# A change to a kernel

A Trainium2 kernel in Tile for eight cores. Each change is traced through the code before it is run; then its result is given, and at the end why.

## The inputs

From the reference program:

~~~python
D_MODEL = 1024
BATCH = 1
SEQ = 1024
DEPTH = 2
N_META = 16
EXPAND = 2
D_INNER = EXPAND * D_MODEL
BLOCK = 128
ROPE_THETA = 10000.0
EPS = 1e-6
NEG_INF = -1e30
MLA_HEADS = 8
MLA_Q_RANK = 384
MLA_KV_RANK = 256
MLA_NOPE = 128
MLA_ROPE = 64
MLA_QK = MLA_NOPE + MLA_ROPE
MLA_V = 128
MLA_WIDTH = MLA_HEADS * MLA_V
SWA_HEADS = 8
SWA_KV_HEADS = 2
SWA_REP = SWA_HEADS // SWA_KV_HEADS
SWA_HEAD_DIM = 128
SWA_WINDOW = 128
SWA_WIDTH = SWA_HEADS * SWA_HEAD_DIM
SWA_KV_WIDTH = SWA_KV_HEADS * SWA_HEAD_DIM
LRU_WIDTH = D_INNER
LRU_BLOCKS = 16
LRU_BLOCK_DIM = LRU_WIDTH // LRU_BLOCKS
LRU_C = 8.0
CONV_WIDTH = 4
CONV_PAD_LEFT = 2
CONV_PAD_RIGHT = 1
EVEN_SPLITS = (MLA_Q_RANK, MLA_KV_RANK, MLA_ROPE, SWA_WIDTH, SWA_KV_WIDTH, SWA_KV_WIDTH, D_INNER)
EVEN_IN = MLA_Q_RANK + MLA_KV_RANK + MLA_ROPE + SWA_WIDTH + 2 * SWA_KV_WIDTH + D_INNER
ODD_SPLITS = (LRU_WIDTH, D_INNER)
ODD_IN = LRU_WIDTH + D_INNER
N_EVEN = (DEPTH + 1) // 2
N_ODD = DEPTH // 2
~~~

The reference program's inputs, by name, type and shape, before any split over the cores:

~~~text
x: bfloat16 [1, 1024, 1024]
meta_tokens: bfloat16 [16, 1024]
norm_g: bfloat16 [2, 1024]
even_w_in: bfloat16 [1, 1024, 4288]
mla_g_q_lat: bfloat16 [1, 384]
mla_g_kv_lat: bfloat16 [1, 256]
mla_w_uq: bfloat16 [1, 384, 8, 192]
mla_w_ukv: bfloat16 [1, 256, 8, 256]
mla_g_qn: bfloat16 [1, 192]
mla_g_kn: bfloat16 [1, 192]
swa_g_qn: bfloat16 [1, 128]
swa_g_kn: bfloat16 [1, 128]
swa_sink: bfloat16 [1, 8]
even_w_out: bfloat16 [1, 2048, 1024]
odd_w_in: bfloat16 [1, 1024, 4096]
lru_conv_w: bfloat16 [1, 4, 2048]
lru_conv_b: bfloat16 [1, 2048]
lru_w_a: bfloat16 [1, 2, 16, 128, 128]
lru_b_a: bfloat16 [1, 2, 2048]
lru_w_x: bfloat16 [1, 2, 16, 128, 128]
lru_b_x: bfloat16 [1, 2, 2048]
lru_lambda: bfloat16 [1, 2, 2048]
odd_w_out: bfloat16 [1, 2048, 1024]
~~~

## The kernel

This version passes the check below. Parts that the changes do not touch are left out, as marked.

~~~python
import numpy as np
import concourse.bass as bass
from concourse import mybir
from concourse.replica_groups import PhysicalAddress, get_dma_mask_from_physical, logical_to_physical_core_id
BF = mybir.dt.bfloat16
FP = mybir.dt.float32
HF = mybir.dt.float16
ACT = mybir.ActivationFunctionType
ALU = mybir.AluOpType
AX = mybir.AxisListType
W8 = ("core_a", "core_b", "hbm")
GROUPS = [list(range(8))]
T = 1040
EPS = 1e-6
def input_shard_spec():
    return {
        "x": (None, W8, None),
        "mla_w_uq": (None, None, W8, None),
        "mla_w_ukv": (None, None, W8, None),
        "swa_sink": (None, W8),
        "lru_conv_w": (None, None, W8),
        "lru_conv_b": (None, W8),
# ... lines 23 to 30 left out
    def cs(dim):
        inv = (10000.0 ** (-np.arange(0, dim, 2, dtype=np.float32) / dim)).astype(np.float32)
        ang = pos[:, None] * inv[None, :]
        return np.cos(ang).astype(np.float32).T, np.sin(ang).astype(np.float32).T
# ... lines 35 to 69 left out
def kernel(tc, ins, outs):
    nc = tc.nc
    import contextlib
    te, ve, se, gp, sy = nc.tensor, nc.vector, nc.scalar, nc.gpsimd, nc.sync
# ... lines 74 to 79 left out
    def after(dma, ins_):
        tc.add_manual_dep(
            dma.ins, ins_.ins.name,
            mybir.DependencyInfo(mybir.DependencyClass.Sync, mybir.DependencyReason.DATA), reason="pace")
    LNEXP = "natural_log_exp_and_others"
    with contextlib.ExitStack() as es:
        cst = es.enter_context(tc.sbuf_pool(name="cst", bufs=1))
        esp = contextlib.ExitStack()
        psS = esp.enter_context(tc.tile_pool(name="psS", bufs=1, space=bass.MemoryType.PSUM))
        esa = contextlib.ExitStack()
        psA = esa.enter_context(tc.tile_pool(name="psA", bufs=1, space=bass.MemoryType.PSUM))
        def ph(shape=(128, 512), dt=FP, name="h"):
            return psA.tile(list(shape), dt, name=name, tag="h", bufs=6)
        def psw(shape, dt=FP, name="sw"):
            return psS.tile(shape, dt, name=name, tag="sw", bufs=1)
        def psm(shape, dt=FP, name="sm"):
            return psS.tile(shape, dt, name=name, tag="sm", bufs=1)
        es0 = contextlib.ExitStack()
        p0 = es0.enter_context(tc.sbuf_pool(name="p0", bufs=1))
        E = mybir.EngineType
        esm = contextlib.ExitStack()
        esm.enter_context(tc.manual_schedule(engines={E.PE, E.Activation, E.DVE}))
        R_, M_ = slice(0, 1024), slice(1024, 1040)
# ... lines 103 to 105 left out
        xt = cst.tile([128, 1024], BF, name="xt")
        xm = p0.tile([16, 1024], BF, name="xm", tag="th", bufs=2)
        xm2 = cst.tile([2, 1024], BF, name="xm2")
        con = cst.tile([128, con_np.shape[1]], BF, name="con")
        rowsg = cst.tile([16, 128], BF, name="rowsg")
        rows0 = cst.tile([32, 128], BF, name="rows0")
        rows1 = cst.tile([64, 128], BF, name="rows1")
        g0b = p0.tile([128, 1024], BF, name="g0b", tag="qraw")
        wrm = p0.tile([128, 512], BF, name="wrm", tag="warm")
        ve.memset(wrm[:], 0.0)
        ve.memset(rows0[:], 0.0)
        epsc = cst.tile([128, 1], FP, name="epsc")
        ve.memset(epsc[:], EPS)
        epsc2 = cst.tile([1, 1], FP, name="epsc2")
        gp.memset(rows1[:], 0.0)
        sy.dma_start(out=xt[:], in_=ins["x"][0])
        se.dma_start(out=xm[:], in_=ins["meta_tokens"][:, :])
        sy.dma_start(out=con[:, 0:576], in_=con_d[:, 0:576])
        se.dma_start(out=g0b[:], in_=ins["norm_g"][0:1, :].to_broadcast([128, 1024]))
        conh0 = con[:, 0:320].bitcast(HF)
        identh, onesh, perm64 = conh0[:, 0:128], conh0[:, 128:256], conh0[:, 256:320]
# ... lines 127 to 130 left out
        G1 = 8
        GQL, GKL, GKR, SGK, SGQ = 0, 3, 5, 6, 7
        GQN, GQR, GKN = 0, 1, 2
        CW, CB, BA, BX, LAM = 4, 12, 14, 18, 22
        def row0(r, src, n=1, w=128):
            se.dma_start(out=rows0[r:r + n, 0:w], in_=src)
        def row1(r, src, n=1, lo=0, hi=128):
            sy.dma_start(out=rows1[r:r + n, lo:hi], in_=src)
        w_sp = p0.tile([128, 8, 1216], BF, name="w_sp", tag="A")
# ... lines 140 to 143 left out
        w_q = p0.tile([128, 8, 128], BF, name="w_q")
# ... lines 145 to 150 left out
        town = p0.tile([128, 4, 144], HF, name="town")
        sy.dma_start(out=town[:], in_=own_d[bass.ds(pid, 1)].rearrange("o p a f -> (o p) a f"))
        wps = ph(name="wps")
        def warm(n):
            for _ in range(n):
                te.matmul(wps[:], wrm[:, 0:128], wrm[:], start=True, stop=True)
        warm(14)
        def rstd(out, in_, d, tmp):
            p = in_.shape[0]
            se.activation(tmp, in_, ACT.Ln, bias=epsc[0:p, :], scale=1.0 / d)
            se.activation(out, tmp, ACT.Exp, scale=-0.5)
        zst = p0.tile([128, 1], FP, name="zst")
        zr = p0.tile([128, 1], FP, name="zr")
        zl = p0.tile([128, 1], FP, name="zl")
        mst = p0.tile([16, 1], FP, name="mst")
        mrs = p0.tile([16, 1], FP, name="mrs")
        mls = p0.tile([16, 1], FP, name="mls")
        junk = p0.tile([128, 1024], BF, name="junk", tag="mpt", bufs=2)
        junk2 = p0.tile([16, 1024], BF, name="junk2", tag="th", bufs=2)
# ... lines 170 to 174 left out
        zt = p0.tile([128, 1024], HF, name="zt", tag="mpt", bufs=2)
        zsend = p0.tile([128, 8, 128], HF, name="zsend")
        zc = p0.tile([128, 8, 144], HF, name="zc")
# ... lines 178 to 190 left out
        zall = p0.tile([128, 8, 8, 128], HF, name="zall")
        pace = p0.tile([1, 8], FP, name="pace")
        paced = []
        def nosync(a, b):
            tc.add_manual_dep(a.ins, b.ins.name,
                              mybir.DependencyInfo(mybir.DependencyClass.NoSync, mybir.DependencyReason.DATA),
                              reason="issue order")
        def gate_dma(trig):
            n = len(paced)
            m = gp.memset(pace[:, n:n + 1], 0.0)
            nosync(m, trig)
            paced.append(m)
            return m
        def coll(o, i, stream, **kw):
            with tc.collective(replica_groups=GROUPS, shared_outs=[o], sems=1, stream=stream) as cc:
                inc = cc.remote_dma_broadcast_einops(o, i, remote_sem=cc.sems[0], **kw)
                cc.wait_inc(cc.sems[0], inc, acquire=[o])
                return cc.last_trigger
        coll(zall[:], zsend[:], "s0", repeat="R p k f -> S p R k f")
        zm = p0.tile([16, 1024], HF, name="zm", tag="th", bufs=2)
# ... lines 211 to 215 left out
        def ld(o, i, a=None):
            d_ = sy.dma_start(out=o, in_=i)
            after(d_, zcopy if a is None else a)
        wuq = p0.tile([128, 3, 192], BF, name="wuq")
        ld(wuq[:], ins["mla_w_uq"][0, :, 0, :].rearrange("(k p) e -> p k e", p=128))
        wukv = p0.tile([128, 2, 256], BF, name="wukv")
        ld(wukv[:], ins["mla_w_ukv"][0, :, 0, :].rearrange("(k p) e -> p k e", p=128))
        ld(con[:, 576:], con_d[:, 576:])
        w_g = p0.tile([128, 8, 2, 128], BF, name="w_g", tag="wg")
# ... lines 225 to 237 left out
        sink = p0.tile([128, 1], BF, name="sink")
        sy.dma_start(out=sink[:], in_=ins["swa_sink"][0:1, 0:1].to_broadcast([128, 1]))
        SCQ, SKV, SKP, NA = 0, 384, 640, 768
        SKS, SVS, NB = 0, 256, 512
        sndA = p0.tile([128, NA], HF, name="sndA")
        sndB = p0.tile([128, NB], HF, name="sndB")
        met = p0.tile([128, 8, 16], HF, name="met")
        kp2 = p0.tile([128, 2, 144], HF, name="kp2")
        cols0 = cst.tile([128, 32], FP, name="cols0")
# ... lines 247 to 250 left out
        for col, nb in ((0, 3), (384, 2)):
# ... lines 252 to 257 left out
            sq = p0.tile([128, nb, 144], BF, name="sq%d" % nb)
# ... lines 259 to 264 left out
        rs = p0.tile([128, 2, 144], FP, name="lrs")
        rl = p0.tile([128, 2, 144], FP, name="lrl")
        def lat_stats(i, nb, dim):
            for b in range(nb):
                te.matmul(lst[i], onesb, lps[2 * i + 1][:, b], start=b == 0, stop=b == nb - 1)
            rstd(rs[:, i], lst[i], dim, rl[:, i])
        def lat_out(i, nb, off, mb):
            lp = lps[2 * i]
            r3 = rs[:, i:i + 1]
            ve.tensor_tensor(sndA[:, off:off + nb * 128].rearrange("p (b f) -> p b f", b=nb), lp[:, :, 0:128],
                             r3[:, :, 0:128].to_broadcast([128, nb, 128]), ALU.mult)
            return ve.tensor_tensor(met[:, mb:mb + nb], lp[:, :, 128:144],
                                    r3[:, :, 128:144].to_broadcast([128, nb, 16]), ALU.mult)
        lat_stats(0, 3, 384.0)
        psq = p0.tile([64, 144], BF, name="psq")
        se.activation(psq[:], pp[:], ACT.Square)
        lat_stats(1, 2, 256.0)
        pab = p0.tile([64, 2, 144], HF, name="pab")
# ... lines 283 to 296 left out
        latA = p0.tile([128, 8, NA], HF, name="latA")
        acopy = gate_dma(coll(latA[:], sndA[:], "s1", repeat="R p f -> S p R f"))
        ld(w_sp[:, :, 704:1216], win[:, :, 1728:2240], acopy)
        tab = p0.tile([128, 3, T], HF, name="tab", tag="C")
        ld(tab[:], tab_d[:, :, :], acopy)
        wuf = p0.tile([128, 3, 256], HF, name="wuf")
        wkf = p0.tile([128, 2, 256], HF, name="wkf")
# ... lines 304 to 311 left out
        gs = p0.tile([128, 2, T], HF, name="gs")
        def gate(m, c, act=False):
            gb = ph(name="gb")
            for k in range(8):
                te.matmul(gb[:], w_g[:, k, m], zall[:, 4 * c:4 * c + 4, k, :], start=k == 0, stop=k == 7)
            (se.copy if act else ve.tensor_copy)(gs[:, m, c * 512:c * 512 + 512], gb[:])
        def gate_meta():
            gm = ph([128, 2, 16], name="gm")
            for m in range(2):
                for k in range(8):
                    te.matmul(gm[:, m], w_g[:, k, m], zc[:, k, 128:144], start=k == 0, stop=k == 7)
            ve.tensor_copy(gs[:, :, M_], gm[:])
        def silu2(m):
            th = p0.tile([128, T], HF, name="thg", tag="th", bufs=2)
            se.activation(th[:], gs[:, m], ACT.Tanh, scale=0.5)
            ve.scalar_tensor_tensor(gs[:, m], th[:], 1.0, gs[:, m], ALU.add, ALU.mult)
        sqq = p0.tile([128, T], BF, name="sqq", tag="th", bufs=2)
        qraw = p0.tile([128, T], HF, name="qraw", tag="qraw")
# ... lines 330 to 341 left out
        def qstats(out, sqs):
            ve.memset(out[:], 1.0)
            for t in range(9):
                n = 128 if t < 8 else 16
                for i, (s_, pr) in enumerate(sqs):
                    te.matmul(out[0:n, t:t + 1], s_[0:pr, t * 128:t * 128 + n], onesb[0:pr, 0:1],
                              start=i == 0, stop=i == len(sqs) - 1)
        def qscale(nsc, sc, ss, d):
            tmp = p0.tile([128, 9], FP, name="qsl", tag="qsl", bufs=2)
            rstd(sc[:], ss[:], float(d), tmp[:])
            ve.tensor_scalar(nsc[:], sc[:], -float(d) ** -0.5, None, ALU.mult)
            ve.tensor_scalar(sc[:], sc[:], float(d) ** -0.5, None, ALU.mult)
        gate(1, 0)
        gate(1, 1)
        scq = p0.tile([128, 9], FP, name="scq")
        nscq = p0.tile([128, 9], FP, name="nscq")
# ... lines 358 to 360 left out
        cols = cst.tile([128, 64], FP, name="cols")
        rps1 = psm([128, 64], BF, name="rps1")
        te.transpose(rps1[:], rows1[:], identb[0:64, 0:64])
        ve.tensor_copy(cols[:], rps1[:])
        colsg = cst.tile([128, 16], FP, name="colsg")
        rpsg = psm([128, 16], BF, name="rpsg")
        te.transpose(rpsg[:], rowsg[:], identb[0:16, 0:16])
        ve.tensor_copy(colsg[:], rpsg[:])
        mm_ = psm([128, 5, 16], name="mm_")
        CS = (slice(0, 512), slice(512, 1024))
        ksq = p0.tile([128, T], BF, name="ksq", tag="sqt", bufs=2)
        rkb = p0.tile([128, T], FP, name="rkb", tag="D")
        rkl = rkb
        k1T = p0.tile([128, T], HF, name="k1T")
        k2T = p0.tile([128, T], HF, name="k2T")
        q1T = p0.tile([128, T], HF, name="q1T")
        q2T = p0.tile([128, T], HF, name="q2T")
        sq1 = p0.tile([128, T], BF, name="sq1", tag="sqt", bufs=2)
        sq2 = p0.tile([128, T], BF, name="sq2", tag="th", bufs=2)
# ... lines 380 to 391 left out
        def uq(i, co, c):
            pb = ph(name="uq")
            for k in range(3):
                te.matmul(pb[:], wuf[:, k, co:co + 128],
                          latA[:, 4 * c:4 * c + 4, k * 128:k * 128 + 128], start=k == 0, stop=k == 2)
            return pb
        def uqm(i, co):
            for k in range(3):
                te.matmul(mm_[:, i], wuf[:, k, co:co + 128], met[:, k], start=k == 0, stop=k == 2)
# ... lines 401 to 432 left out
        sqk = p0.tile([128, 2, 144], BF, name="sqk")
        se.activation(sqk[:], kp[:], ACT.Square)
        kst = ph([128, 2, 144], name="kst")
        vsm = p0.tile([16, 256], HF, name="vsm")
# ... lines 437 to 440 left out
        krs = p0.tile([128, 2, 144], FP, name="krs")
        krl = p0.tile([128, 2, 144], FP, name="krl")
        rstd(krs[:], kst[:], 128.0, krl[:])
        se.copy(sndB[:, SVS:SVS + 256], np1[:])
        kn_ = p0.tile([128, 2, 144], HF, name="kn_")
        ve.scalar_tensor_tensor(kn_[:], kp[:], cols0[:, SGK:SGK + 1], krs[:], ALU.mult, ALU.mult)
        kab = p0.tile([128, 2, 2, 144], HF, name="kab")
        for q in range(2):
            ve.tensor_tensor(kab[:, q], kn_[:], town[:, q:q + 1, :].to_broadcast([128, 2, 144]), ALU.mult)
        tmg = p0.tile([128, T], HF, name="tmg")
# ... lines 451 to 463 left out
        latB = p0.tile([128, 8, NB], HF, name="latB")
        kcopy = gate_dma(coll(latB[:], sndB[:], "s2", repeat="R p f -> S p R f"))
        w0 = cst.tile([128, 16, 1024], BF, name="w0")
# ... lines 467 to 469 left out
        w1r = cst.tile([128, 8, 4, 128], BF, name="w1r")
# ... lines 471 to 473 left out
        wlr = cst.tile([128, 2, 2, 2, 128], BF, name="wlr")
# ... lines 475 to 477 left out
        w1f = w1r.bitcast(HF) if hasattr(w1r, "bitcast") else w1r[:].bitcast(HF)
# ... lines 479 to 491 left out
        scm = p0.tile([128, 9], FP, name="scm")
        nscm = p0.tile([128, 9], FP, name="nscm")
        qscale(nscm, scm, ssm, 192)
        qab = p0.tile([128, 2, T], HF, name="qab")
        qsT = p0.tile([128, T], HF, name="qsT", tag="qraw")
        for q in range(2):
            ve.tensor_tensor(qab[:, q], qraw[:], tab[:, q], ALU.mult)
        vv = p0.tile([128, 9, 128], HF, name="vv")
        for t0 in (0, 4, 8):
# ... lines 501 to 519 left out
        ksT = p0.tile([128, T], HF, name="ksT")
        vsw = p0.tile([128, 8, 128], HF, name="vsw")
        vsmw = p0.tile([16, 128], HF, name="vsmw")
        ve.tensor_copy(ksT[:, R_].rearrange("p (r f) -> p r f", r=8), latB[:, :, bass.ds(g4 * 128 + SKS, 128)])
        ve.tensor_copy(vsw[:], latB[:, :, bass.ds(g4 * 128 + SVS, 128)])
        ve.tensor_copy(ksT[:, M_], met[:, bass.ds(g4 + 6, 1), :].rearrange("p a f -> p (a f)"))
        ve.tensor_copy(vsmw[:], vsm[:, bass.ds(g4 * 128, 128)])
        spl = cst.tile([128, 4], FP, name="spl")
        ab = cst.tile([128, 4], FP, name="ab")
        bh = cst.tile([128, 8], FP, name="bh")
        ve.tensor_scalar(spl[:], cols[:, LAM:LAM + 4], -1.0, None, ALU.mult)
        ve.tensor_tensor(ab[:], spl[:], cols[:, LAM:LAM + 4], ALU.max)
        se.activation(ab[:], ab[:], ACT.Exp, scale=-1.0)
        se.activation(ab[:], ab[:], ACT.Ln, bias=1.0)
        ve.scalar_tensor_tensor(spl[:], spl[:], 0.0, ab[:], ALU.max, ALU.add)
        ve.tensor_scalar(spl[:], spl[:], -4.0, None, ALU.mult)
        ve.tensor_scalar(bh[:], cols[:, BA:BA + 8], 0.5, None, ALU.mult)
        cdg = cst.tile([128, 8, 128], HF, name="cdg")
        for i in range(8):
            gp.tensor_scalar(cdg[:, i], identh, cols[:, CW + i:CW + i + 1], 1.0, ALU.mult, ALU.mult)
        for k in range(8):
            gp.tensor_scalar(w1f[:, k], w1r[:, k], colsg[:, G1 + k:G1 + k + 1], 1.0, ALU.mult, ALU.mult)
        nsink = p0.tile([128, 1], FP, name="nsink")
        ve.tensor_scalar(nsink[:], sink[:], -1.0, None, ALU.mult)
        ys = [cst.tile([128, 8, 130], BF, name="ys%d" % m) for m in range(2)]
        def epi_a(t0, nt, linv):
            n = 128 if t0 < 8 else 16
            dg = p0.tile([128, 4, 128], HF, name="dg", tag="dg", bufs=2)
            ve.tensor_tensor(dg[0:n, 0:nt, 0:n], identh[0:n, 0:n].unsqueeze(1).to_broadcast([n, nt, n]),
                             linv[0:n, t0:t0 + nt].unsqueeze(2).to_broadcast([n, nt, n]), ALU.mult)
            return dg
        def epi_b(t0, nt, dg, lb):
            n = 128 if t0 < 8 else 16
            te.matmul(lb[:, 0:nt * n], onesh[0:n, :], dg[0:n, 0:nt, 0:n], start=True, stop=True)
        def epi_c(m, t0, nt, o, lb):
            w = nt * (128 if t0 < 8 else 16)
            gl = p0.tile([128, 512], HF, name="gl", tag="gl", bufs=2)
            ve.scalar_tensor_tensor(gl[:, 0:w], lb[:, 0:w], 0.5, gs[:, m, t0 * 128:t0 * 128 + w], ALU.mult, ALU.mult)
            if t0 < 8:
                ve.tensor_tensor(ys[m][:, t0:t0 + nt, 0:128], o.rearrange("p (s f) -> p s f", s=nt),
                                 gl[:, 0:w].rearrange("p (s f) -> p s f", s=nt), ALU.mult)
            else:
                ve.tensor_tensor(ys[m][:, :, 128:130], o.rearrange("p (s f) -> p s f", s=8),
                                 gl[:, 0:16].rearrange("p (s f) -> p s f", s=8), ALU.mult)
        snm = p0.tile([128, 9], FP, name="snm")
        sl_ = p0.tile([128, 9], FP, name="sl_")
        ve.memset(snm[:], 0.0)
        ve.memset(sl_[:], 0.5)
        smr = p0.tile([128, 9], FP, name="smr")
        ssk = p0.tile([128, 9], FP, name="ssk")
        slv = p0.tile([128, 9], FP, name="slv")
        sinkf = p0.tile([128, 1], FP, name="sinkf")
        ve.tensor_copy(sinkf[:], sink[:])
        st = {}
        def kbs_of(t):
            if t == 8:
                return [(0, 0)], 0, 144, 128
            if 0 < t < 7:
                return [(0, t - 1), (128, t + 1), (256, t)], 0, 400, 384
            return [(128, 1 if t == 0 else 6), (256, t)], 128, 400, 384
        def swa_s(t):
            n = 128 if t < 8 else 16
            tc0 = t * 128
            qt = qsT[:, tc0:tc0 + n]
            sc = psw([128, 400], name="sc")
            st["sc", t] = sc
            if t == 8:
                te.matmul(sc[0:n, 0:128], qt, ksT[:, 0:128], start=True, stop=False)
                te.matmul(sc[0:n, 0:128], identb[0:16, 0:16], masks[0:16, 256:384], start=False, stop=True)
                te.matmul(sc[0:n, 128:144], qt, ksT[:, M_], start=True, stop=True)
            else:
                if 0 < t < 7:
                    te.matmul(sc[:, 0:256], qt,
                              ksT[:, R_].rearrange("p (b f) -> p b f", f=128)[:, t - 1:t + 2:2, :],
                              start=True, stop=False)
                    te.matmul(sc[:, 0:256], identb, masks[:, 0:256], start=False, stop=True)
                else:
                    kb = 1 if t == 0 else 6
                    mo = 128 if t == 0 else 0
                    te.matmul(sc[:, 128:256], qt, ksT[:, kb * 128:kb * 128 + 128], start=True, stop=False)
                    te.matmul(sc[:, 128:256], identb, masks[:, mo:mo + 128], start=False, stop=True)
                te.matmul(sc[:, 256:384], qt, ksT[:, tc0:tc0 + 128], start=True, stop=True)
                te.matmul(sc[:, 384:400], qt, ksT[:, M_], start=True, stop=True)
        def swa_max(t):
            n = 128 if t < 8 else 16
            _, lo, hi, _ = kbs_of(t)
            ve.tensor_reduce(smr[0:n, t:t + 1], st["sc", t][0:n, lo:hi], AX.X, ALU.max)
            ve.tensor_scalar(snm[0:n, t:t + 1], smr[0:n, t:t + 1], nscq[0:n, t:t + 1], nsink[0:n, :], ALU.mult, ALU.min)
        def swa_exp(t):
            n = 128 if t < 8 else 16
            _, lo, hi, _ = kbs_of(t)
            pt = p0.tile([128, 400], HF, name="spt", tag="spt", bufs=2)
            st["pt", t] = pt
            se.activation(pt[0:n, lo:hi], st["sc", t][0:n, lo:hi], ACT.Exp, bias=snm[0:n, t:t + 1],
                          scale=scq[0:n, t:t + 1], accum_out=sl_[0:n, t:t + 1])
            se.activation(ssk[0:n, t:t + 1], snm[0:n, t:t + 1], ACT.Exp, bias=sinkf[0:n, :])
        def swa_norm(t):
            n = 128 if t < 8 else 16
            _, lo, hi, _ = kbs_of(t)
            c_ = slice(t, t + 1)
            pt = st["pt", t]
            ve.tensor_tensor(slv[0:n, c_], sl_[0:n, c_], ssk[0:n, c_], ALU.add)
            ve.reciprocal(slv[0:n, c_], slv[0:n, c_])
            ve.tensor_scalar(pt[0:n, lo:hi], pt[0:n, lo:hi], slv[0:n, c_], None, ALU.mult)
        def swa_tr(t):
            n = 128 if t < 8 else 16
            kbs, _, _, mcol = kbs_of(t)
            nk = len(kbs)
            pt = st["pt", t]
            ptp = psm([128, 8, 128], HF, name="ptp")
            st["ptp", t] = ptp
            for i, (co, kb) in enumerate(kbs):
                te.transpose(ptp[:, i, 0:n], pt[0:n, co:co + 128], identh[0:n, 0:n])
            te.transpose(ptp[0:16, 3, 0:n], pt[0:n, mcol:mcol + 16], identh[0:n, 0:n])
            pts = p0.tile([128, 4, 128], HF, name="pts", tag="pts", bufs=2)
            st["pts", t] = pts
            se.copy(pts[:, 0:nk, 0:n], ptp[:, 0:nk, 0:n])
            se.copy(pts[0:16, 3, 0:n], ptp[0:16, 3, 0:n])
        def swa_pv(t):
            n = 128 if t < 8 else 16
            kbs, _, _, _ = kbs_of(t)
            pts = st["pts", t]
            op_ = st["ptp", t][:, 4:6].rearrange("p a f -> p (a f)").bitcast(FP)
            for i, (co, kb) in enumerate(kbs):
                te.matmul(op_[:, 0:n], vsw[:, kb], pts[:, i, 0:n], start=i == 0, stop=False)
            te.matmul(op_[:, 0:n], vsmw[:], pts[0:16, 3, 0:n], start=False, stop=True)
            if t < 8:
                ve.scalar_tensor_tensor(ys[1][:, t, 0:128], op_[:, 0:128], 0.5, gs[:, 1, t * 128:t * 128 + 128],
                                        ALU.mult, ALU.mult)
            else:
                ve.scalar_tensor_tensor(ys[1][:, :, 128:130], op_[:, 0:16].rearrange("p (s f) -> p s f", s=8), 0.5,
                                        gs[:, 1, M_].rearrange("p (s f) -> p s f", s=8), ALU.mult, ALU.mult)
        sms = p0.tile([128, 9, 16], FP, name="sms")
        mxm = p0.tile([128, 9], FP, name="mxm")
        mxr = p0.tile([128, 9], FP, name="mxr")
        nmx = p0.tile([128, 9], FP, name="nmx")
        lsum = p0.tile([128, 3, 9], FP, name="lsum")
        pT = p0.tile([128, 9, T], HF, name="pT", tag="A")
        pm_all = p0.tile([128, 9, 16], HF, name="pm_all")
        ve.memset(nmx[:], 0.0)
        ve.memset(lsum[:], 0.5)
        def mla_meta():
            smm = pmid([128, 9, 16], name="smm")
            for t in range(9):
                n = 128 if t < 8 else 16
                te.matmul(smm[0:n, t], q1T[:, t * 128:t * 128 + n], k1T[:, M_], start=True, stop=False)
                te.matmul(smm[0:n, t], q2T[:, t * 128:t * 128 + n], k2T[:, M_], start=False, stop=True)
            ve.memset(sms[:], 0.0)
            ve.tensor_copy(sms[:, 0:8], smm[:, 0:8])
            ve.tensor_copy(sms[0:16, 8], smm[0:16, 8])
            ve.tensor_reduce(mxm[:], sms[:], AX.X, ALU.max)
            ve.tensor_tensor(sms[:], sms[:], scm[:].unsqueeze(2).to_broadcast([128, 9, 16]), ALU.mult)
        def mla_s(t):
            n = 128 if t < 8 else 16
            ts_ = slice(t * 128, t * 128 + n)
            sb_ = pbig("ms")
            st["sb", t] = sb_
            for c in range(2):
                te.matmul(sb_[0:n, CS[c]], q1T[:, ts_], k1T[:, CS[c]], start=True, stop=False)
            for c in range(2):
                te.matmul(sb_[0:n, CS[c]], q2T[:, ts_], k2T[:, CS[c]], start=False, stop=True)
        def mla_max(t):
            n = 128 if t < 8 else 16
            ve.tensor_reduce(mxr[0:n, t:t + 1], st["sb", t][0:n], AX.X, ALU.max)
            ve.scalar_tensor_tensor(nmx[0:n, t:t + 1], mxr[0:n, t:t + 1], mxm[0:n, t:t + 1], nscm[0:n, t:t + 1],
                                    ALU.max, ALU.mult)
        def mla_exp(t):
            n = 128 if t < 8 else 16
            pt = p0.tile([128, 1024], HF, name="mpt", tag="mpt", bufs=2)
            st["mpt", t] = pt
            se.activation(pt[0:n], st["sb", t][0:n], ACT.Exp, bias=nmx[0:n, t:t + 1], scale=scm[0:n, t:t + 1],
                          accum_out=lsum[0:n, 0, t:t + 1])
        def mla_tr(t):
            n = 128 if t < 8 else 16
            ts_ = slice(t * 128, t * 128 + n)
            tp = pmid([128, 8, 128], HF, name="mtp")
            for kb in range(8):
                te.transpose(tp[:, kb, 0:n], st["mpt", t][0:n, kb * 128:kb * 128 + 128], identh[0:n, 0:n])
            ve.tensor_copy(pT[:, 0:4, ts_], tp[:, 0:4, 0:n])
            st["tp", t] = tp
        def mla_hi(t):
            n = 128 if t < 8 else 16
            se.copy(pT[:, 4:8, t * 128:t * 128 + n], st["tp", t][:, 4:8, 0:n])
        def grp(t0):
            return (16, 1) if t0 == 8 else (128, 2)
        def grp_a(t0):
            n, nt = grp(t0)
            g_ = slice(t0, t0 + nt)
            ve.tensor_tensor(sms[0:n, g_], sms[0:n, g_], nmx[0:n, g_].unsqueeze(2).to_broadcast([n, nt, 16]), ALU.add)
            se.activation(pm_all[0:n, g_], sms[0:n, g_], ACT.Exp)
        def grp_b(t0):
            n, nt = grp(t0)
            w = n * nt
            g_ = slice(t0, t0 + nt)
            cs_ = slice(t0 * 128, t0 * 128 + w)
            tpm = pmid([16, 4, 128], HF, name="tpm")
            for t in range(t0, t0 + nt):
                te.transpose(tpm[:, t - t0, 0:n], pm_all[0:n, t], identh[0:n, 0:n])
            ve.tensor_reduce(lsum[0:n, 1, g_], pm_all[0:n, g_], AX.X, ALU.add)
            ve.tensor_tensor(lsum[0:n, 2, g_], lsum[0:n, 0, g_], lsum[0:n, 1, g_], ALU.add)
            ve.reciprocal(lsum[0:n, 2, g_], lsum[0:n, 2, g_])
            ve.tensor_copy(pT[0:16, 8, cs_].rearrange("p (a f) -> p a f", a=nt), tpm[:, 0:nt, 0:n])
            st["dg", t0] = epi_a(t0, nt, lsum[:, 2])
        def grp_c(t0):
            n, nt = grp(t0)
            w = n * nt
            cs_ = slice(t0 * 128, t0 * 128 + w)
            op_ = pmid([128, 512], name="opm")
            epi_b(t0, nt, st["dg", t0], op_[:, 256:512])
            for kb in range(8):
                te.matmul(op_[:, 0:w], vv[:, kb], pT[:, kb, cs_], start=kb == 0, stop=False)
            te.matmul(op_[:, 0:w], vv[0:16, 8], pT[0:16, 8, cs_], start=False, stop=True)
            epi_c(0, t0, nt, op_[:, 0:w], op_[:, 256:512])
        hps = [None] * 3
        HK = ((0, 3), (3, 3), (6, 2))
        def out_res(g):
            k0, nk = HK[g]
            hp = hps[g]
            first = True
            for k in range(k0, k0 + nk):
                ds_ = slice(k * 128, k * 128 + 128)
                te.matmul(hp[:, k - k0, 0:128], xt[:, ds_], identb, start=first, stop=False, skip_group_check=True)
                first = False
                te.matmul(hp[:, k - k0, 128:130], xm2[:, ds_], identb[0:2, 0:2], start=False, stop=False, skip_group_check=True)
        def out_part(g, m):
            k0, nk = HK[g]
            hp = hps[g]
            for k in range(k0, k0 + nk):
                ds_ = slice(k * 128, k * 128 + 128)
                for r in range(8):
                    te.matmul(hp[:, k - k0], w0[:, m * 8 + r, ds_], yr[m][:, r],
                              start=False, stop=m == 0 and r == 7, skip_group_check=True)
        yr = [cst.tile([128, 8, 130], BF, name="yr%d" % m) for m in range(2)]
        def swa_step(j, m0, m1):
            if 0 < j <= 9:
                swa_pv(j - 1)
            if j < 8:
                swa_s(j + 1)
                swa_max(j + 1)
            m0()
            if j < 9:
                swa_norm(j)
                swa_tr(j)
            m1()
            if j < 8:
                swa_exp(j + 1)
        esa.close()
        esb = contextlib.ExitStack()
        psB = esb.enter_context(tc.tile_pool(name="psB", bufs=1, space=bass.MemoryType.PSUM))
        def pbig(name):
            return psB.tile([128, 1024], FP, name=name, tag="big", bufs=2)
        def pmid(shape, dt=FP, name="mid"):
            return psB.tile(shape, dt, name=name, tag="mid", bufs=2)
        se.preload_act_table(ACT.Tanh)
        order = [8, 0, 1, 2, 3, 4, 5, 6, 7]
        def start0():
            mla_meta()
            mla_s(8)
            mla_max(8)
            silu2(1)
        def start1():
            mla_s(0)
            mla_max(0)
            mla_exp(8)
            silu2(0)
            grp_a(8)
        swa_s(0)
        swa_max(0)
        swa_exp(0)
        swa_step(0, start0, start1)
        for i, t in enumerate(order):
            def m0():
                if i < 8:
                    mla_exp(order[i + 1])
                mla_tr(t)
            def m1():
                if i < 7:
                    mla_s(order[i + 2])
                    mla_max(order[i + 2])
                mla_hi(t)
            swa_step(1 + i, m0, m1)
# ... lines 801 to 808 left out
            if i % 2 == 1 and i < 8:
                grp_a(t)
        coll(yr[1][:], ys[1][:], "s0", rearrange="R p S f -> S p R f")
# ... lines 812 to 814 left out
        grp_c(6)
        coll(yr[0][:], ys[0][:], "s1", rearrange="R p S f -> S p R f")
        out_part(0, 1)
        hps[1] = psm([128, 3, 130], name="hp1")
# ... lines 819 to 823 left out
        psD = esd.enter_context(tc.tile_pool(name="psD", bufs=1, space=bass.MemoryType.PSUM))
        es1 = contextlib.ExitStack()
        p1 = es1.enter_context(tc.sbuf_pool(name="p1", bufs=1))
        hps[2] = psD.tile([128, 3, 130], FP, name="hp2", tag="hp2", bufs=1)
        out_res(2)
        out_part(2, 1)
        hT = p1.tile([128, 8, 130], FP, name="hT")
        hsq = p1.tile([128, 8, 130], BF, name="hsq")
        hss = psD.tile([128, 130], FP, name="hss", tag="hss", bufs=1)
# ... lines 833 to 838 left out
        hrs = p1.tile([128, 130], FP, name="hrs")
        hrl = p1.tile([128, 130], FP, name="hrl")
        rstd(hrs[:], hss[:], 1024.0, hrl[:])
        z1s = [p1.tile([128, 4, 130], HF, name="z1s%d" % h) for h in range(2)]
        z1 = [p1.tile([128, 8, 4, 130], HF, name="z1_%d" % h, tag="z1_%d" % h) for h in range(2)]
# ... lines 844 to 847 left out
        hhi = p1.tile([128, 8, 128], BF, name="hhi")
        hlo = p1.tile([128, 8, 128], BF, name="hlo")
# ... lines 850 to 854 left out
        w2 = p1.tile([128, 16, 1024], BF, name="w2")
# ... lines 856 to 860 left out
        psC = es.enter_context(tc.tile_pool(name="psC", bufs=1, space=bass.MemoryType.PSUM))
        def b3(name):
            return psC.tile([128, 1536], FP, name=name, tag="b3", bufs=2)
        def m1(name, shape=(128, 512)):
            return psC.tile(list(shape), FP, name=name, tag="m1", bufs=2)
        CH = ((0, 512), (512, 1024), (1024, 1040))
        def p1half(b, c, name):
            pb = m1(name)
            for k in range(8):
                te.matmul(pb[:], w1f[:, k, b], z1[k // 4][:, 4 * c:4 * c + 4, k % 4, 0:128], start=k == 0, stop=k == 7)
            return pb
        us = [p1.tile([128, T + 3], HF, name="u%d" % j) for j in range(2)]
        xcs = [p1.tile([128, T], HF, name="xc%d" % j) for j in range(2)]
# ... lines 874 to 876 left out
        def u_half(j, c):
            pb = p1half(j, c, "ub")
            se.copy(us[j][:, 18 + 512 * c:18 + 512 * c + 512], pb[:])
        def u_meta(j):
            pm_ = m1("um", (128, 8, 2))
            for k in range(8):
                te.matmul(pm_[:], w1f[:, k, j], z1[k // 4][:, :, k % 4, 128:130], start=k == 0, stop=k == 7)
            se.copy(us[j][:, 2:18], pm_[:].rearrange("p a f -> p (a f)"))
        def conv(j):
            cb = b3("cb")
            for c0, c1 in CH:
                for tp_ in range(4):
                    te.matmul(cb[:, c0:c1], cdg[:, tp_ * 2 + j], us[j][:, c0 + tp_:c1 + tp_], start=tp_ == 0, stop=tp_ == 3)
            for c0, c1 in ((0, 512), (512, 1040)):
                ve.tensor_scalar(xcs[j][:, c0:c1], cb[:, c0:c1], cols[:, CB + j:CB + j + 1], None, ALU.add)
        ths, as_, hds = {}, {}, {}
        def ri(j, d, q):
            rb = b3("rb")
            for c0, c1 in CH:
                te.matmul(rb[:, c0:c1], wlr[:, q, d, j], xcs[j][:, c0:c1], start=True, stop=True)
            th = p1.tile([128, T], HF, name="thl", tag="thl%d" % q, bufs=2)
            bc = bh[:, q * 4 + d * 2 + j:q * 4 + d * 2 + j + 1]
            se.activation(th[:], rb[:, 0:T], ACT.Tanh, bias=bc, scale=0.5)
            ths[j, d, q] = th
        def ae(j, d):
            sc_ = spl[:, d * 2 + j:d * 2 + j + 1]
            a = p1.tile([128, T], FP, name="a", tag="a", bufs=2)
            se.activation(a[:], ths[j, d, 0][:], ACT.Exp, bias=sc_, scale=sc_)
            ve.tensor_scalar(a[:], a[:], 1.0, None, ALU.min)
            a2 = p1.tile([128, T], FP, name="a2", tag="a2", bufs=2)
            ve.tensor_tensor(a2[:], a[:], a[:], ALU.mult)
            t1 = p1.tile([128, T], HF, name="t1", tag="t1", bufs=2)
            ve.scalar_tensor_tensor(t1[:], ths[j, d, 1][:], 1.0, xcs[j][:], ALU.add, ALU.mult)
            as_[j, d] = a, a2, t1
        def scan(j, d):
            a, a2, t1 = as_[j, d]
            s = p1.tile([128, T], HF, name="s", tag="s", bufs=2)
            se.activation(s[:], a2[:], ACT.Sqrt, bias=0.25, scale=-0.25)
            bb = p1.tile([128, T], HF, name="bb", tag="bb", bufs=2)
            ve.tensor_tensor(bb[:], t1[:], s[:], ALU.mult)
            h_ = p1.tile([128, T], HF, name="h_", tag="h%d" % d, bufs=2)
            if d == 0:
                ve.tensor_tensor_scan(h_[:], a[:], bb[:], 0.0, ALU.mult, ALU.add)
            else:
                ve.tensor_tensor_scan(h_[:, ::-1], a[:, ::-1], bb[:, ::-1], 0.0, ALU.mult, ALU.add)
            hds[j, d] = h_
        ggs = [p1.tile([128, 1024], HF, name="gg%d" % j) for j in range(2)]
        def g1(j, c):
            pb = p1half(2 + j, c, "g1")
            th = p1.tile([128, 512], HF, name="thg", tag="thg", bufs=2)
            se.activation(th[:], pb[:], ACT.Tanh, scale=0.5)
            ve.scalar_tensor_tensor(ggs[j][:, 512 * c:512 * c + 512], th[:], 1.0, pb[:], ALU.add, ALU.mult)
        y1s = [p1.tile([128, 8, 128], BF, name="y1s%d" % j) for j in range(2)]
        y1r = [p1.tile([128, 8, 128], BF, name="y1r%d" % j) for j in range(2)]
        def ysend(j):
            hs = p1.tile([128, 1024], HF, name="hs", tag="hs", bufs=2)
            ve.tensor_tensor(hs[:], hds[j, 0][:, 16:], hds[j, 1][:, 16:], ALU.add)
            ve.scalar_tensor_tensor(y1s[j][:], hs[:].rearrange("p (s f) -> p s f", s=8), 0.5,
                                    ggs[j][:].rearrange("p (s f) -> p s f", s=8), ALU.mult, ALU.mult)
            coll(y1r[j][:], y1s[j][:], "s%d" % j, rearrange="R p S f -> S p R f")
# ... lines 937 to 971 left out
        def fpart(q, j):
            for r in range(8):
                te.matmul(fps[q][:, 0:256], y1r[j][:, r], w2[:, 2 * r + j, q * 256:q * 256 + 256], start=False,
                          stop=j == 1 and r == 7, skip_group_check=True)
# ... lines 976 to 980 left out
        fin = p1.tile([128, 4, 256], BF, name="fin")
        fall = [p1.tile([128, 8, 256], BF, name="fall%d" % q, tag=("z1_0", "z1_1", "a2", "a2")[q],
# ... lines 983 to 1008 left out
~~~

## The check

Each version is built for the chip and then run in the instruction-level simulator with its race detector on. The run must end, and the outputs must be finite and agree with the reference within bounds. A version can fail by a data race, a semaphore race, a deadlock, NaN or inf, wrong values, a read of memory that it has not written, or a refusal by the build. The simulator fills memory that was never written with NaN and refuses most reads of bytes that still belong to an earlier tile. Tile gives a tile its slot at its first write; tiles of one tag take their slots in the order in which the code first writes them, while other ready work may be reordered; a deadlock over slots is found when the kernel is built.

## Change 1, to the kernel above

~~~diff
--- before.py
+++ after.py
@@ -324,7 +324,8 @@
         def silu2(m):
             th = p0.tile([128, T], HF, name="thg", tag="th", bufs=2)
             se.activation(th[:], gs[:, m], ACT.Tanh, scale=0.5)
-            ve.scalar_tensor_tensor(gs[:, m], th[:], 1.0, gs[:, m], ALU.add, ALU.mult)
+            gp.tensor_scalar(th[:], th[:], 1.0, 0.5, ALU.add, ALU.mult)
+            gp.tensor_tensor(gs[:, m], th[:], gs[:, m], ALU.mult)
         sqq = p0.tile([128, T], BF, name="sqq", tag="th", bufs=2)
         qraw = p0.tile([128, T], HF, name="qraw", tag="qraw")
         qm = psm([128, 16], name="qm")
@@ -366,6 +367,16 @@
         rpsg = psm([128, 16], BF, name="rpsg")
         te.transpose(rpsg[:], rowsg[:], identb[0:16, 0:16])
         ve.tensor_copy(colsg[:], rpsg[:])
+        spl = cst.tile([128, 4], FP, name="spl")
+        ab = cst.tile([128, 4], FP, name="ab")
+        bh = cst.tile([128, 8], FP, name="bh")
+        ve.tensor_scalar(spl[:], cols[:, LAM:LAM + 4], -1.0, None, ALU.mult)
+        ve.tensor_tensor(ab[:], spl[:], cols[:, LAM:LAM + 4], ALU.max)
+        se.activation(ab[:], ab[:], ACT.Exp, scale=-1.0)
+        se.activation(ab[:], ab[:], ACT.Ln, bias=1.0)
+        ve.scalar_tensor_tensor(spl[:], spl[:], 0.0, ab[:], ALU.max, ALU.add)
+        ve.tensor_scalar(spl[:], spl[:], -4.0, None, ALU.mult)
+        ve.tensor_scalar(bh[:], cols[:, BA:BA + 8], 0.5, None, ALU.mult)
         mm_ = psm([128, 5, 16], name="mm_")
         CS = (slice(0, 512), slice(512, 1024))
         ksq = p0.tile([128, T], BF, name="ksq", tag="sqt", bufs=2)
@@ -524,43 +535,9 @@
         ve.tensor_copy(vsw[:], latB[:, :, bass.ds(g4 * 128 + SVS, 128)])
         ve.tensor_copy(ksT[:, M_], met[:, bass.ds(g4 + 6, 1), :].rearrange("p a f -> p (a f)"))
         ve.tensor_copy(vsmw[:], vsm[:, bass.ds(g4 * 128, 128)])
-        spl = cst.tile([128, 4], FP, name="spl")
-        ab = cst.tile([128, 4], FP, name="ab")
-        bh = cst.tile([128, 8], FP, name="bh")
-        ve.tensor_scalar(spl[:], cols[:, LAM:LAM + 4], -1.0, None, ALU.mult)
-        ve.tensor_tensor(ab[:], spl[:], cols[:, LAM:LAM + 4], ALU.max)
-        se.activation(ab[:], ab[:], ACT.Exp, scale=-1.0)
-        se.activation(ab[:], ab[:], ACT.Ln, bias=1.0)
-        ve.scalar_tensor_tensor(spl[:], spl[:], 0.0, ab[:], ALU.max, ALU.add)
-        ve.tensor_scalar(spl[:], spl[:], -4.0, None, ALU.mult)
-        ve.tensor_scalar(bh[:], cols[:, BA:BA + 8], 0.5, None, ALU.mult)
-        cdg = cst.tile([128, 8, 128], HF, name="cdg")
-        for i in range(8):
-            gp.tensor_scalar(cdg[:, i], identh, cols[:, CW + i:CW + i + 1], 1.0, ALU.mult, ALU.mult)
-        for k in range(8):
-            gp.tensor_scalar(w1f[:, k], w1r[:, k], colsg[:, G1 + k:G1 + k + 1], 1.0, ALU.mult, ALU.mult)
         nsink = p0.tile([128, 1], FP, name="nsink")
         ve.tensor_scalar(nsink[:], sink[:], -1.0, None, ALU.mult)
         ys = [cst.tile([128, 8, 130], BF, name="ys%d" % m) for m in range(2)]
-        def epi_a(t0, nt, linv):
-            n = 128 if t0 < 8 else 16
-            dg = p0.tile([128, 4, 128], HF, name="dg", tag="dg", bufs=2)
-            ve.tensor_tensor(dg[0:n, 0:nt, 0:n], identh[0:n, 0:n].unsqueeze(1).to_broadcast([n, nt, n]),
-                             linv[0:n, t0:t0 + nt].unsqueeze(2).to_broadcast([n, nt, n]), ALU.mult)
-            return dg
-        def epi_b(t0, nt, dg, lb):
-            n = 128 if t0 < 8 else 16
-            te.matmul(lb[:, 0:nt * n], onesh[0:n, :], dg[0:n, 0:nt, 0:n], start=True, stop=True)
-        def epi_c(m, t0, nt, o, lb):
-            w = nt * (128 if t0 < 8 else 16)
-            gl = p0.tile([128, 512], HF, name="gl", tag="gl", bufs=2)
-            ve.scalar_tensor_tensor(gl[:, 0:w], lb[:, 0:w], 0.5, gs[:, m, t0 * 128:t0 * 128 + w], ALU.mult, ALU.mult)
-            if t0 < 8:
-                ve.tensor_tensor(ys[m][:, t0:t0 + nt, 0:128], o.rearrange("p (s f) -> p s f", s=nt),
-                                 gl[:, 0:w].rearrange("p (s f) -> p s f", s=nt), ALU.mult)
-            else:
-                ve.tensor_tensor(ys[m][:, :, 128:130], o.rearrange("p (s f) -> p s f", s=8),
-                                 gl[:, 0:16].rearrange("p (s f) -> p s f", s=8), ALU.mult)
         snm = p0.tile([128, 9], FP, name="snm")
         sl_ = p0.tile([128, 9], FP, name="sl_")
         ve.memset(snm[:], 0.0)
@@ -568,6 +545,8 @@
         smr = p0.tile([128, 9], FP, name="smr")
         ssk = p0.tile([128, 9], FP, name="ssk")
         slv = p0.tile([128, 9], FP, name="slv")
+        onec = p0.tile([128, 1], FP, name="onec")
+        gp.memset(onec[:], -1.0)
         sinkf = p0.tile([128, 1], FP, name="sinkf")
         ve.tensor_copy(sinkf[:], sink[:])
         st = {}
@@ -618,9 +597,9 @@
             _, lo, hi, _ = kbs_of(t)
             c_ = slice(t, t + 1)
             pt = st["pt", t]
-            ve.tensor_tensor(slv[0:n, c_], sl_[0:n, c_], ssk[0:n, c_], ALU.add)
-            ve.reciprocal(slv[0:n, c_], slv[0:n, c_])
-            ve.tensor_scalar(pt[0:n, lo:hi], pt[0:n, lo:hi], slv[0:n, c_], None, ALU.mult)
+            gp.tensor_tensor(slv[0:n, c_], sl_[0:n, c_], ssk[0:n, c_], ALU.add)
+            gp.tensor_tensor(slv[0:n, c_], slv[0:n, c_], onec[0:n, :], ALU.pow)
+            gp.tensor_scalar(pt[0:n, lo:hi], pt[0:n, lo:hi], slv[0:n, c_], 1.0, ALU.mult, ALU.mult)
         def swa_tr(t):
             n = 128 if t < 8 else 16
             kbs, _, _, mcol = kbs_of(t)
@@ -644,11 +623,10 @@
                 te.matmul(op_[:, 0:n], vsw[:, kb], pts[:, i, 0:n], start=i == 0, stop=False)
             te.matmul(op_[:, 0:n], vsmw[:], pts[0:16, 3, 0:n], start=False, stop=True)
             if t < 8:
-                ve.scalar_tensor_tensor(ys[1][:, t, 0:128], op_[:, 0:128], 0.5, gs[:, 1, t * 128:t * 128 + 128],
-                                        ALU.mult, ALU.mult)
+                ve.tensor_tensor(ys[1][:, t, 0:128], op_[:, 0:128], gs[:, 1, t * 128:t * 128 + 128], ALU.mult)
             else:
-                ve.scalar_tensor_tensor(ys[1][:, :, 128:130], op_[:, 0:16].rearrange("p (s f) -> p s f", s=8), 0.5,
-                                        gs[:, 1, M_].rearrange("p (s f) -> p s f", s=8), ALU.mult, ALU.mult)
+                ve.tensor_tensor(ys[1][:, :, 128:130], op_[:, 0:16].rearrange("p (s f) -> p s f", s=8),
+                                 gs[:, 1, M_].rearrange("p (s f) -> p s f", s=8), ALU.mult)
         sms = p0.tile([128, 9, 16], FP, name="sms")
         mxm = p0.tile([128, 9], FP, name="mxm")
         mxr = p0.tile([128, 9], FP, name="mxr")
@@ -689,6 +667,7 @@
             st["mpt", t] = pt
             se.activation(pt[0:n], st["sb", t][0:n], ACT.Exp, bias=nmx[0:n, t:t + 1], scale=scm[0:n, t:t + 1],
                           accum_out=lsum[0:n, 0, t:t + 1])
+            se.activation(pm_all[0:n, t], sms[0:n, t], ACT.Exp, bias=nmx[0:n, t:t + 1], accum_out=lsum[0:n, 1, t:t + 1])
         def mla_tr(t):
             n = 128 if t < 8 else 16
             ts_ = slice(t * 128, t * 128 + n)
@@ -702,34 +681,40 @@
             se.copy(pT[:, 4:8, t * 128:t * 128 + n], st["tp", t][:, 4:8, 0:n])
         def grp(t0):
             return (16, 1) if t0 == 8 else (128, 2)
-        def grp_a(t0):
-            n, nt = grp(t0)
-            g_ = slice(t0, t0 + nt)
-            ve.tensor_tensor(sms[0:n, g_], sms[0:n, g_], nmx[0:n, g_].unsqueeze(2).to_broadcast([n, nt, 16]), ALU.add)
-            se.activation(pm_all[0:n, g_], sms[0:n, g_], ACT.Exp)
+        def mla_norm(t, eng):
+            n = 128 if t < 8 else 16
+            c_ = slice(t, t + 1)
+            pt = st["mpt", t]
+            eng.tensor_tensor(lsum[0:n, 2, c_], lsum[0:n, 0, c_], lsum[0:n, 1, c_], ALU.add)
+            if eng is ve:
+                ve.reciprocal(lsum[0:n, 2, c_], lsum[0:n, 2, c_])
+            else:
+                gp.tensor_tensor(lsum[0:n, 2, c_], lsum[0:n, 2, c_], onec[0:n, :], ALU.pow)
+            eng.tensor_scalar(pt[0:n], pt[0:n], lsum[0:n, 2, c_], 1.0, ALU.mult, ALU.mult)
+            eng.tensor_scalar(pm_all[0:n, t], pm_all[0:n, t], lsum[0:n, 2, c_], 1.0, ALU.mult, ALU.mult)
+        def grp(t0):
+            return (16, 1) if t0 == 8 else (128, 2)
         def grp_b(t0):
             n, nt = grp(t0)
-            w = n * nt
-            g_ = slice(t0, t0 + nt)
-            cs_ = slice(t0 * 128, t0 * 128 + w)
+            cs_ = slice(t0 * 128, t0 * 128 + n * nt)
             tpm = pmid([16, 4, 128], HF, name="tpm")
             for t in range(t0, t0 + nt):
                 te.transpose(tpm[:, t - t0, 0:n], pm_all[0:n, t], identh[0:n, 0:n])
-            ve.tensor_reduce(lsum[0:n, 1, g_], pm_all[0:n, g_], AX.X, ALU.add)
-            ve.tensor_tensor(lsum[0:n, 2, g_], lsum[0:n, 0, g_], lsum[0:n, 1, g_], ALU.add)
-            ve.reciprocal(lsum[0:n, 2, g_], lsum[0:n, 2, g_])
             ve.tensor_copy(pT[0:16, 8, cs_].rearrange("p (a f) -> p a f", a=nt), tpm[:, 0:nt, 0:n])
-            st["dg", t0] = epi_a(t0, nt, lsum[:, 2])
         def grp_c(t0):
             n, nt = grp(t0)
             w = n * nt
             cs_ = slice(t0 * 128, t0 * 128 + w)
-            op_ = pmid([128, 512], name="opm")
-            epi_b(t0, nt, st["dg", t0], op_[:, 256:512])
+            op_ = pmid([128, 256], name="opm")
             for kb in range(8):
                 te.matmul(op_[:, 0:w], vv[:, kb], pT[:, kb, cs_], start=kb == 0, stop=False)
             te.matmul(op_[:, 0:w], vv[0:16, 8], pT[0:16, 8, cs_], start=False, stop=True)
-            epi_c(0, t0, nt, op_[:, 0:w], op_[:, 256:512])
+            if t0 < 8:
+                ve.tensor_tensor(ys[0][:, t0:t0 + nt, 0:128], op_[:, 0:w].rearrange("p (s f) -> p s f", s=nt),
+                                 gs[:, 0, cs_].rearrange("p (s f) -> p s f", s=nt), ALU.mult)
+            else:
+                ve.tensor_tensor(ys[0][:, :, 128:130], op_[:, 0:16].rearrange("p (s f) -> p s f", s=8),
+                                 gs[:, 0, M_].rearrange("p (s f) -> p s f", s=8), ALU.mult)
         hps = [None] * 3
         HK = ((0, 3), (3, 3), (6, 2))
         def out_res(g):
@@ -750,19 +735,6 @@
                     te.matmul(hp[:, k - k0], w0[:, m * 8 + r, ds_], yr[m][:, r],
                               start=False, stop=m == 0 and r == 7, skip_group_check=True)
         yr = [cst.tile([128, 8, 130], BF, name="yr%d" % m) for m in range(2)]
-        def swa_step(j, m0, m1):
-            if 0 < j <= 9:
-                swa_pv(j - 1)
-            if j < 8:
-                swa_s(j + 1)
-                swa_max(j + 1)
-            m0()
-            if j < 9:
-                swa_norm(j)
-                swa_tr(j)
-            m1()
-            if j < 8:
-                swa_exp(j + 1)
         esa.close()
         esb = contextlib.ExitStack()
         psB = esb.enter_context(tc.tile_pool(name="psB", bufs=1, space=bass.MemoryType.PSUM))
@@ -772,32 +744,47 @@
             return psB.tile(shape, dt, name=name, tag="mid", bufs=2)
         se.preload_act_table(ACT.Tanh)
         order = [8, 0, 1, 2, 3, 4, 5, 6, 7]
-        def start0():
-            mla_meta()
-            mla_s(8)
-            mla_max(8)
-            silu2(1)
-        def start1():
-            mla_s(0)
-            mla_max(0)
-            mla_exp(8)
-            silu2(0)
-            grp_a(8)
         swa_s(0)
         swa_max(0)
         swa_exp(0)
-        swa_step(0, start0, start1)
+        swa_norm(0)
+        silu2(1)
+        mla_meta()
+        mla_s(8)
+        mla_max(8)
+        mla_exp(8)
+        mla_norm(8, ve)
+        swa_s(1)
+        swa_max(1)
+        swa_tr(0)
+        mla_s(0)
+        swa_exp(1)
+        swa_norm(1)
+        swa_pv(0)
+        mla_max(0)
+        silu2(0)
         for i, t in enumerate(order):
-            def m0():
-                if i < 8:
-                    mla_exp(order[i + 1])
-                mla_tr(t)
-            def m1():
-                if i < 7:
-                    mla_s(order[i + 2])
-                    mla_max(order[i + 2])
-                mla_hi(t)
-            swa_step(1 + i, m0, m1)
+            j = i + 1
+            if j < 8:
+                swa_s(j + 1)
+            if i < 8:
+                mla_exp(order[i + 1])
+            mla_tr(t)
+            if j < 9:
+                swa_tr(j)
+            if j < 8:
+                swa_max(j + 1)
+                swa_exp(j + 1)
+                swa_norm(j + 1)
+            if i < 8:
+                mla_norm(order[i + 1], gp if i < 7 else ve)
+            if i < 7:
+                mla_s(order[i + 2])
+            if j < 9:
+                swa_pv(j)
+            if i < 7:
+                mla_max(order[i + 2])
+            mla_hi(t)
             if i == 0:
                 grp_b(8)
             elif i == 1:
@@ -806,14 +793,18 @@
                 grp_b(t - 1)
             elif i > 2:
                 grp_c(t - 2)
-            if i % 2 == 1 and i < 8:
-                grp_a(t)
-        coll(yr[1][:], ys[1][:], "s0", rearrange="R p S f -> S p R f")
+            if i == 7:
+                coll(yr[1][:], ys[1][:], "s0", rearrange="R p S f -> S p R f")
         se.preload_act_table_set(LNEXP)
         hps[0] = psw([128, 3, 130], name="hp0")
         out_res(0)
         grp_c(6)
         coll(yr[0][:], ys[0][:], "s1", rearrange="R p S f -> S p R f")
+        cdg = cst.tile([128, 8, 128], HF, name="cdg")
+        for i in range(8):
+            gp.tensor_scalar(cdg[:, i], identh, cols[:, CW + i:CW + i + 1], 1.0, ALU.mult, ALU.mult)
+        for k in range(8):
+            gp.tensor_scalar(w1f[:, k], w1r[:, k], colsg[:, G1 + k:G1 + k + 1], 1.0, ALU.mult, ALU.mult)
         out_part(0, 1)
         hps[1] = psm([128, 3, 130], name="hp1")
         out_res(1)
~~~

### Trace

1. Hunks in order.
   - `silu2`: the DVE fuse becomes two `gp` ops on `th` (tag "th") and `gs`, with the 0.5 folded in.
   - `spl`, `ab`, `bh` move up behind `colsg`.
   - `cdg` and the `w1f` scaling leave their place, and `epi_a/b/c` (tags "dg", "gl") go.
   - `onec` [128,1] is new, filled with -1.0.
   - `swa_norm` moves to `gp`, with `ALU.pow`.
   - `swa_pv` loses its 0.5.
   - `mla_exp` gains an exp of the meta scores with `accum_out`.
   - `grp_a` is replaced by `mla_norm`. `grp_b` and `grp_c` are cut down, and `opm` becomes [128,256].
   - `swa_step`, `start0`, `start1` are replaced by a straight prologue and a new loop body.
   - The collective of `ys[1]` moves into trip 7. `cdg` and `w1f` follow the collective of `ys[0]`.

2. Is the gate still scaled once? `gp.tensor_scalar(th, th, 1.0, 0.5, add, mult)` gives (tanh(g/2)+1)/2, and the next op multiplies by `gs`, which is silu. Both consumers lost their factor: `swa_pv` uses plain `op_*gs`, and `grp_c` uses `op_*gs` where `epi_c` had 0.5. The removed `epi_c` was the only other printed consumer of the finished gate in `gs` that scaled by 0.5. The factors agree.

3. Are the moved `spl` lines fed? `ve.tensor_copy(cols[:], rps1[:])` stands before them and fills all 64 columns, LAM=22 among them. Exp and Ln there sit among `rstd` calls that use the same two functions. `ab` is written before each activation reads it. The loads of `rows1` are partly left out, but they must precede the transpose in either version. Nothing opens here.

4. Are the `gp` operands legal? `th`, `gs`, `slv`, `sl_`, `ssk`, `onec`, `pt`, `lsum`, `pm_all` are all SBUF tiles; the Trainium skill's PSUM page bars GpSimd from PSUM, and none of these is there. `gp.tensor_scalar` with a [P,1] pointer and 1.0 has the form the `cdg` line uses. `pow` on `[n,1]` with `onec[0:n,:]`: the shapes match, and `gp.memset(onec[:], -1.0)` covers all 128 partitions before the first `swa_norm`. x to the -1 is the reciprocal. The Trainium skill does not say whether this engine has pow, so a residue remains that no printed line settles.

5. Can the divisor be zero or negative? In SWA, `snm` is min(-max*scale, -sink), so either one key term or `ssk` is 1, and the sum is at least about 1. In MLA, `nmx` uses the max of `mxr` and `mxm`, so one of the two sums holds a 1. The pow base is positive and no NaN follows.

6. Meta exp: `sms` is filled, reduced and scaled by `scm` in `mla_meta`. The old path added `nmx` and then took exp; the new one passes `bias=nmx[0:n,t:t+1]`. `mla_max(8)` precedes `mla_exp(8)`. Trip 0 runs `mla_exp(0)` after the prologue's `mla_max(0)`. Trip i runs `mla_max(order[i+2])`, used by the exp of trip i+1. `lsum[:,1]` is now written by fp32 `accum_out`, replacing the reduce. Values match.

7. SWA scores, tag "sw", one slot. Prologue: s(0), max(0), exp(0), then s(1) once sc(0) has had its last read; max(1), exp(1). Trip 0 has j=1: s(2) follows exp(1). Trip 3: s(5) follows exp(4) of trip 2. Trip 6: s(8) follows exp(7). Trips 7 and 8 write none. No writer waits for a later reader in program order.

8. Tag "sm", one slot. tr(0), pv(0), then per trip tr(j) and pv(j), j=1..8 over trips 0..7. `ptp` is [128,8,128] fp16, 2048 bytes, one bank. pv(j) writes slots 4:6 after the ACT copies into `pts`, since PE and ACT access one bank of one tile there, which Tile serialises. Its start flag clears bits, not data. tr(j+1) comes after the DVE read in pv(j). This holds.

9. "spt", two slots: pt(0), pt(1), then pt(2) in trip 0 after tr(0). pt(j+1) in trip i reuses pt(j-1), transposed a trip earlier. `swa_norm(j+1)` stands before the next trip's `swa_tr`, so PE waits for the `gp` write.

10. "mpt", two slots: mpt(8), then mpt(0) in trip 0. Trip 1 writes mpt(1) in the slot of mpt(8), whose eight transposes ran in trip 0's `mla_tr(8)`. Trip 7 writes mpt(7) over mpt(5), transposed in trip 6. `mla_norm` writes in place between exp and transpose: `ve` for tile 8, `gp` for trips 0..6, `ve` in trip 7. Each `mla_tr(t)` is one trip later, and Tile orders write and read.

11. "big", two slots of two banks: ms(8), ms(0), then ms(1) in trip 0 after exp(8); ms(2) in trip 1 after exp(0). Banks: 4 for big, 2 for mid, 2 for `psS`, which makes 8. The smaller `opm` stays one bank.

12. "mid", two slots: smm, mtp(8), tpm(8), mtp(0), and so on alternating. mtp(i) needs the slot of mtp(i-1), whose last reader is `mla_hi` of the earlier trip, or that of the group tile between them, read by DVE in that trip. The group tile of trip i likewise needs a slot whose last reader, `mla_hi` or DVE, is traced before it. At trip 0, tpm(8) takes smm's slot, already copied. Could DVE and ACT collide on mtp's bank? Both are tracked accesses of one tile, serialised by Tile.

13. Are the groups complete? Trip 2 (t=1) calls `grp_b(0)`, covering tiles 0 and 1; `mla_norm(1)` was traced in trip 1. Trip 3 calls `grp_c(0)`; pT of tiles 0 and 1 was finished in trips 1 and 2. Trip 8 calls `grp_b(6)`, with tile 7 normalised in trip 7, and `grp_c(6)` follows. Trip 1's body is left out apart from its branch line.

14. Is `ys[1]` whole at the collective? It is traced in trip 7 after `swa_pv(8)`, and pv(0) to pv(7) precede it. `silu2(1)` precedes pv(0). `silu2(0)` precedes every `grp_c`. Streams s0 and s1 keep their order.

15. Can an engine cycle form? PE, ACT and DVE follow written order; each wait found above points backwards. `gp` may reorder ready work, yet its tasks in the loop claim no shared slot first, and trip 7 puts the norm on `ve`, so none queues behind the collective. `cdg` and `w1f` have their own storage in `cst`; their first readers are `conv` and `p1half`, later. A cycle was not found.

16. Leftover names: no printed call to `grp_a`, `epi_*` or `swa_step` remains. The second `grp` is identical. Space falls: "dg" gave 2048 bytes and "gl" 2048, and `onec` adds little.

17. Weighing: no fault met. The riskiest access is the in-place `gp` normalisation of `mpt` and `spt` between ACT and PE, closed by its trace position ahead of the next trip's `mla_tr` and `swa_tr`. The unresolved part is pow on GpSimd. The forecast is a pass.

Verdict before the run: it passes the check (chance of passing: 76 in 100).

### Result

The version passed the check.

## Why change 1 passed

A near version was refused by the build:

~~~text
AssertionError: tensor_scalar on nc.gpsimd: op0=divide and op1=bypass must each be one of bypass, add, subtract, mult, max, min, is_equal, is_gt, is_ge, is_le, is_lt, the Pool engine's TENSOR_SCALAR op set (neuron-cc: NCC_IXCG966 "Instruction engine check failed (Pool)"; a bit-vector op pair is a Vector-engine-only form there, NCC_IBIR766). not_equal and the bit-vector ops run on nc.vector.tensor_scalar; divide, pow, mod and abs_max on neither engine's tensor_scalar
~~~

From that version to this one:

~~~diff
--- before.py
+++ after.py
@@ -546,4 +546,6 @@
         ssk = p0.tile([128, 9], FP, name="ssk")
         slv = p0.tile([128, 9], FP, name="slv")
+        onec = p0.tile([128, 1], FP, name="onec")
+        gp.memset(onec[:], -1.0)
         sinkf = p0.tile([128, 1], FP, name="sinkf")
         ve.tensor_copy(sinkf[:], sink[:])
@@ -597,5 +599,6 @@
             pt = st["pt", t]
             gp.tensor_tensor(slv[0:n, c_], sl_[0:n, c_], ssk[0:n, c_], ALU.add)
-            gp.tensor_scalar(pt[0:n, lo:hi], pt[0:n, lo:hi], slv[0:n, c_], None, ALU.divide)
+            gp.tensor_tensor(slv[0:n, c_], slv[0:n, c_], onec[0:n, :], ALU.pow)
+            gp.tensor_scalar(pt[0:n, lo:hi], pt[0:n, lo:hi], slv[0:n, c_], 1.0, ALU.mult, ALU.mult)
         def swa_tr(t):
             n = 128 if t < 8 else 16
@@ -684,6 +687,10 @@
             pt = st["mpt", t]
             eng.tensor_tensor(lsum[0:n, 2, c_], lsum[0:n, 0, c_], lsum[0:n, 1, c_], ALU.add)
-            eng.tensor_scalar(pt[0:n], pt[0:n], lsum[0:n, 2, c_], None, ALU.divide)
-            eng.tensor_scalar(pm_all[0:n, t], pm_all[0:n, t], lsum[0:n, 2, c_], None, ALU.divide)
+            if eng is ve:
+                ve.reciprocal(lsum[0:n, 2, c_], lsum[0:n, 2, c_])
+            else:
+                gp.tensor_tensor(lsum[0:n, 2, c_], lsum[0:n, 2, c_], onec[0:n, :], ALU.pow)
+            eng.tensor_scalar(pt[0:n], pt[0:n], lsum[0:n, 2, c_], 1.0, ALU.mult, ALU.mult)
+            eng.tensor_scalar(pm_all[0:n, t], pm_all[0:n, t], lsum[0:n, 2, c_], 1.0, ALU.mult, ALU.mult)
         def grp(t0):
             return (16, 1) if t0 == 8 else (128, 2)
~~~

The change could most easily have broken at the division moved to GpSimd. The near version wrote `gp.tensor_scalar(pt[0:n, lo:hi], pt[0:n, lo:hi], slv[0:n, c_], None, ALU.divide)` and, in `mla_norm`, `eng.tensor_scalar(..., None, ALU.divide)`. The build refused it: `op0=divide` lies outside the Pool engine's TENSOR_SCALAR set, and the message adds that divide and pow run on neither engine's `tensor_scalar`.

Here the reciprocal is a separate step. `gp.tensor_tensor(slv[0:n, c_], slv[0:n, c_], onec[0:n, :], ALU.pow)` raises the sum to `onec`, filled by `gp.memset(onec[:], -1.0)`. The `ve` branch calls `ve.reciprocal`. The scalings then use only `ALU.mult, ALU.mult`, which the message lists as allowed. That pow is accepted in GpSimd's `tensor_tensor` is shown by the pass.

Values hold because the tanh half is folded into `gp.tensor_scalar(th[:], th[:], 1.0, 0.5, ALU.add, ALU.mult)` while `swa_pv` and `grp_c` drop their 0.5. The sums are positive, since `snm` and `nmx` make the largest term about 1. In each trip the norms are written before the next trip's `swa_tr` and `mla_tr`, so Tile makes the transposes wait.

On a chip. No chip run of this version is shown, and a pass in the simulator leaves that open.

The trace in hindsight. The forecast was right. Step 4 decided it: it checked the Pool operands and left pow on `tensor_tensor` open; the run settles that doubt for the build and simulator. It did not test the op set of `tensor_scalar`, beyond matching `mult, mult` to the `cdg` line, which is where the near version failed.

Steps 7 and 12 hold on a recount. Each `swa_s` after the first follows the exp that last reads the "sw" slot. From trip 1 on, the `mtp` tile of a trip can take the slot of the previous trip's or that of the group tile between them, provided that trip 1's left-out body writes one "mid" tile; the last reader of either is traced before it. Step 15 is wrong that `w1f` has storage of its own: it is `w1r` seen through a bitcast, so the scaling is in place. Its argument stands, because `w1r` is a `cst` tile and the scaling claims no new slot.

Step 13 rested on trip 1's left-out body and on the left-out condition above `grp_b(t - 1)`, and step 3 on the left-out loads of `rows1`.

To carry over. When a divide or reciprocal moves from the Vector engine to GpSimd, check each op against that instruction's own allowed set on that engine: here `tensor_scalar` refuses divide, while `tensor_tensor` took pow with a -1.0 tile.
